# A change to a kernel

A Trainium2 kernel in raw Bass. Each change is traced through the code before it is run; then its result is given, and at the end why.

## The inputs

From the reference program:

~~~python
D_MODEL = 2048
BATCH = 1
SEQ = 256
DEPTH = 2
N_MEM = 256
EPS = 1e-6
N_EVEN = (DEPTH + 1) // 2
N_ODD = DEPTH // 2
SB_HEADS = 4
SB_HEAD_DIM = 256
SB_WIDTH = SB_HEADS * SB_HEAD_DIM
SB_BLOCK = 128
SB_MASK_VALUE = -1e4
POOL_WINDOWS = (2, 4, 8, 16)
POOL_GROUPS = len(POOL_WINDOWS)
POOL_WIDTH = D_MODEL - SB_WIDTH
POOL_GROUP_DIM = POOL_WIDTH // POOL_GROUPS
EVEN_IN = 3 * SB_WIDTH + POOL_WIDTH
GLA_HEADS = 4
GLA_KEY_DIM = D_MODEL // 2
GLA_VAL_DIM = D_MODEL
GLA_HK = GLA_KEY_DIM // GLA_HEADS
GLA_HV = GLA_VAL_DIM // GLA_HEADS
GLA_GATE_RANK = 16
GLA_GATE_NORMALIZER = 16.0
GLA_CHUNK = 64
ODD_IN = 2 * GLA_KEY_DIM + 2 * GLA_VAL_DIM + GLA_GATE_RANK
X_HEADS = 4
X_HEAD_DIM = D_MODEL // X_HEADS
D_FF = -(-8 * D_MODEL // (3 * 256)) * 256
kernel_name = "stickbreak_pool_gla_hybrid_trunk"
F32 = jnp.float32
_drawn_inputs = setup_inputs
def setup_inputs(seed: int = 0) -> dict:
    key = jax.random.key(seed)
    ks = jax.random.split(key, 20)
    def nrm(k, shape, fan_in):
        return jax.random.normal(k, shape, F32) * (fan_in ** -0.5)
    D = D_MODEL
    return {
        "x": jax.random.normal(ks[0], (BATCH, SEQ, D), F32),
        "mem": jax.random.normal(ks[1], (BATCH, N_MEM, D), F32),
        "norms": 1.0 + 0.1 * jax.random.normal(ks[2], (DEPTH, 6, D), F32),
        "mem_norm": 1.0 + 0.1 * jax.random.normal(ks[3], (D,), F32),
        "even_w_in": nrm(ks[4], (N_EVEN, D, EVEN_IN), D),
        "pool_w": nrm(ks[5], (N_EVEN, POOL_GROUPS, POOL_GROUP_DIM, POOL_GROUP_DIM), POOL_GROUP_DIM),
        "pool_scale": 1.0 + 0.1 * jax.random.normal(ks[6], (N_EVEN, POOL_WIDTH), F32),
        "even_w_out": nrm(ks[7], (N_EVEN, D, D), D),
        "odd_w_in": nrm(ks[8], (N_ODD, D, ODD_IN), D),
        "gla_gate_w": nrm(ks[9], (N_ODD, GLA_GATE_RANK, GLA_KEY_DIM), GLA_GATE_RANK),
        "gla_gate_b": 0.1 * jax.random.normal(ks[10], (N_ODD, GLA_KEY_DIM), F32),
        "gla_gnorm": 1.0 + 0.1 * jax.random.normal(ks[11], (N_ODD, GLA_HV), F32),
        "odd_w_out": nrm(ks[12], (N_ODD, GLA_VAL_DIM, D), GLA_VAL_DIM),
        "xattn_wq": nrm(ks[13], (DEPTH, D, D), D),
        "xattn_wk": nrm(ks[14], (DEPTH, D, D), D),
        "xattn_wv": nrm(ks[15], (DEPTH, D, D), D),
        "xattn_wo": nrm(ks[16], (DEPTH, D, D), D),
        "ffn_w_gate": nrm(ks[17], (DEPTH, D, D_FF), D),
        "ffn_w_up": nrm(ks[18], (DEPTH, D, D_FF), D),
        "ffn_w_down": nrm(ks[19], (DEPTH, D_FF, D), D_FF),
    }
def setup_inputs(seed=0):
    import zlib
    import numpy as np
    out = dict(_drawn_inputs(seed))
    spreads = {}
    factors = {}
    for name, (base, spread) in spreads.items():
        noise = np.random.default_rng([zlib.crc32(name.encode()), seed]).standard_normal(out[name].shape)
        drawn = base * np.exp(spread * noise) if base else spread * noise
        out[name] = __import__('jax').numpy.asarray(drawn.astype(out[name].dtype))
    for name, factor in factors.items():
        out[name] = (out[name] * factor).astype(out[name].dtype)
    return out
~~~

## The kernel

This version passes the check below. Parts that the changes do not touch are left out, as marked.

~~~python
from collections import namedtuple
from contextlib import ExitStack
import concourse.bass as bass
from concourse import mybir
F32 = mybir.dt.float32
F32R = mybir.dt.float32r
ALU = mybir.AluOpType
ACT = mybir.ActivationFunctionType
AX_X = mybir.AxisListType.X
P = 128
NB = 512
EPS = 1e-6
MASKED = -1e4
CHUNK = 2048
W_SLOTS = 4
HALF = CHUNK // 2
WIDE = 5
WORK = 4
# ... lines 19 to 21 left out
def build(nc, x, mem, norms, mem_norm, even_w_in, pool_w, pool_scale, even_w_out, odd_w_in, gate_w,
          gate_b, gnorm, odd_w_out, wq, wk, wv, wo, w_gate, w_up, w_down, out):
    T, D = x.shape
    MT = T // P
    KT = D // P
    FF = w_gate.shape[2]
    FT = FF // P
    LAYERS = norms.shape[0]
    SBH, SBD = 4, 256
    SBW = SBH * SBD
    GH, GK, GV, CH = 4, 256, 512, 64
    NCH = T // CH
    RANK = gate_w.shape[0]
    XH, XD = 4, D // 4
    assert (T, D, MT, KT, LAYERS) == (256, 2048, 2, 16, 2) and FF % NB == 0
    plan = {}
# ... lines 38 to 40 left out
    def stage(name, seven=(), rounds=0, rows=0, taken=True):
        pl = plan[name] = dict(at, strips=[])
# ... lines 43 to 57 left out
            slot_free.append((0, 2 * (at["c"] + k + 1)))
        at["c"] += rows
        at["n"] += rows
        at["a"] += 1 if rows else 0
# ... lines 62 to 72 stand in the diff
            stage("sb_qk", (False, True), rounds=2)
            stage("sb_z", rounds=1)
            stage("sb_vu", (True, True))
            stage("sb_sum", rounds=1)
            stage("sb_pv", rounds=1)
            stage("pool_mean", rounds=1)
            stage("pool_map", rounds=1)
        else:
            stage("gla_qk", (False, True), rounds=2)
# ... lines 82 to 88 stand in the diff
            stage("gla_t", rounds=2)
        stage(f"mix_out{l}", (False, False))
        stage(f"pre_x{l}", rounds=2)
        stage(f"xq{l}", (False, True), rounds=2)
        stage(f"x_s{l}", rounds=1)
# ... lines 94 to 101 left out
    SUM_STAGES = ["mk0", "sb_qk", "xq0", "gu0", "gla_qk", "xq1", "gu1"]
    def strip_of(name, i=0):
        return plan[name]["strips"][i]
# ... lines 105 to 108 left out
    with ExitStack() as ctx:
# ... lines 110 to 121 left out
        KB = 1024
# ... lines 123 to 131 left out
        nat = sb("nat", [2, MT, NB])
# ... lines 133 to 148 left out
        qx = place("qx", [KT, T], F32, area)
        px = place("px", [XH, MT, T], F32, area + 48 * KB)
        pxt = px
        qk = place("qk", [KT, T], F32, area)
        vu = place("vu", [MT, D], F32, area + 16 * KB)
        zs = place("zs", [SBH, 384], F32, area + 32 * KB)
        sp_t = place("sp_t", [SBH, 384], F32, area + 38 * KB)
        band = place("band", [4, MT, T], F32, area + 44 * KB)
        pooled = place("pooled", [8, T], F32, area)
        pw = place("pw", [4, 2, 256], F32, area + 8 * KB)
        gv = place("gv", [MT, D], F32, area + 16 * KB)
# ... lines 160 to 175 left out
        ident = sb("ident", [P])
        tri = sb("tri", [P])
        ones = sb("ones", [P])
        vec_rows = sb("vec_rows", [P])
        vec = sb("vec", [16])
# ... lines 181 to 196 left out
        ps = ctx.enter_context(nc.psum_tensor("ps", [P, 8, NB], F32))
# ... lines 198 to 201 left out
        snap = sem("snap")
# ... lines 203 to 212 left out
        w_used = sem("w_used")
        m0_done = sem("m0_done")
        bank_free = [sem(f"bank_free{i}") for i in range(8)]
        work_full = [None] * WORK + [sem(f"work_full{i}") for i in range(WORK, 8)]
# ... lines 217 to 221 left out
        kv_out = [sem(f"kv_out{i}") for i in range(2 * LAYERS)]
        kv_in = sem("kv_in")
        small_in = sem("small_in")
# ... lines 225 to 229 left out
        consts_done = sem("consts_done")
        vec_done = sem("vec_done")
# ... lines 232 to 240 left out
        z_done = sem("z_done")
        z_masked = sem("z_masked")
        l_done = sem("l_done")
        sp_done = sem("sp_done")
# ... lines 245 to 262 left out
        band_done = sem("band_done")
# ... lines 264 to 268 left out
            def then(ins):
                n[0] += 1
                ins.then_inc(s, 1)
                eng.wait_ge(s, n[0])
# ... lines 273 to 306 left out
                    strips("sb_qk", even_w_in)
# ... lines 308 to 310 left out
                    strips("gla_qk", odd_w_in)
                    strips("gla_v", odd_w_in, 2 * GH * GK)
# ... lines 313 to 456 left out
        def _(act):
            then = stepper(act, act_step)
# ... lines 459 to 471 left out
            def split_halves(st, s):
# ... lines 473 to 475 left out
                for h in range(2):
                    part = slice(h * HALF, (h + 1) * HALF)
                    nc.scalar.activation(w_hi[:, c % W_SLOTS, part], src[:, part], ACT.Copy).then_inc(hi_done, 1)
            nothing = lambda: None
            def lead(st, before_1=nothing, before_3=nothing):
                if st.g is None:
                    split(st, 0)
                    before_1()
                    split(st, 1)
                    split(st, 2)
                    before_3()
                    split(st, 3)
                    return
                hi(st.c, landed(st.n + B11))
                before_1()
                act.wait_ge(add_done, 4 * st.g + 1)
                hi(st.c + 1, w_sum[:, (st.c + 1) % W_SLOTS, :])
                act.wait_ge(add_done, 4 * st.g + 3)
                hi(st.c + 2, wide[(st.n + B11) % WIDE][:])
                before_3()
                hi(st.c + 3, landed(st.n + B21))
            def rest8(st, before_5=nothing, before_7=nothing):
                split(st, 4)
                before_5()
                split(st, 5)
                split(st, 6)
                before_7()
                split(st, 7)
            def rest11(st, q_sb, p5_sb, reuse=(), before_5=nothing, before_9=nothing):
# ... lines 505 to 540 left out
            def token_hi(name):
                s_sum, s_hi, _ = sums_of(name)
                act.wait_ge(sums_done, SUM_STAGES.index(name) + 1)
                nc.scalar.activation(s_hi[:], s_sum[:], ACT.Copy).then_inc(sums_hi, 1)
# ... lines 545 to 547 left out
            def round_transposes(name, m):
                pl = plan[name]
                for b in range(4):
                    act.wait_ge(work_full[WORK + b], pl["rf"] + m + 1)
                    nc.scalar.activation(
                        act_hi[:, 4 * b:4 * b + 4, m * P:(m + 1) * P],
                        ps[:, WORK + b, :].rearrange("p (k t) -> p k t", t=P), ACT.Copy).then_inc(hi_ev, 1)
            def take_m0(st, q, dst, func=ACT.Copy, reuse=()):
                def run():
                    act.wait_ge(m0_done, st.a + q + 1)
                    for free in reuse:
# ... lines 559 to 565 stand in the diff
                        def run():
                            b = WORK + 2 * q
                            act.wait_ge(work_full[b], pl["rf"] + i + 1)
                            nc.scalar.activation(dst[:, 8 * i + 4 * q:8 * i + 4 * q + 2, :],
                                                 ps[:, b, :].rearrange("p (k t) -> p k t", t=T), ACT.Copy)\
                                .then_inc(bank_free[b], 1)
                        return run
                    def reuse(q, i=i):
# ... lines 574 to 592 stand in the diff
                for b, part in banks:
                    banks_squared[0] += 1
                    act.wait_ge(y_scaled, banks_squared[0])
                    bank = ps[:, b, :]
                    nc.scalar.activation(bank, bank, ACT.Square, accum_out=ssq_part[:, m, part:part + 1])\
# ... lines 598 to 652 left out
            for l in range(LAYERS):
# ... lines 654 to 656 left out
                take_k = transposed(f"mk{l}", kx, mv[0])
                def store_k():
# ... lines 659 to 661 left out
                    act.dma_start(kv_dram[l, 0], kx[:].rearrange("p k t -> p (k t)")).then_inc(kv_out[2 * l], 16)
                if l:
                    act.wait_ge(kv_out[2 * l - 1], 16)
# ... lines 665 to 667 left out
                    act.wait_ge(bank_free[b], mv[1].u + 2)
                act.dma_start(kv_dram[l, 1], vx[:].rearrange("p m n -> p (m n)")).then_inc(kv_out[2 * l + 1], 16)
            for l in range(LAYERS):
                if l == 0:
# ... lines 672 to 692 stand in the diff
                    round_tiles("sb_pv", [(WORK + h, 0) for h in range(SBH)], 0, 8)
                    pl = plan["pool_mean"]
                    for b in (4, 6):
                        act.wait_ge(work_full[b], pl["rf"] + 1)
# ... lines 697 to 699 left out
                    act.wait_ge(vec_done, 1)
                    round_tiles("pool_map", [(WORK + g, 0) for g in range(4)], 8, 8, scale=vec[:, 0:8])
                else:
                    def gate_rank():
                        act.wait_ge(gate_in, 16 * 2)
                        nc.scalar.activation(gw_hi[:], gw_raw[:], ACT.Copy).then_inc(gw_done, 1)
                    v_strips, r_strips = plan["gla_v"]["strips"], plan["gla_r"]["strips"]
                    transposed("gla_qk", qk, v_strips[0], gate_rank)()
                    pl = plan["gla_g"]
                    for t in range(8):
                        b, j = WORK + t // 2, t % 2
                        act.wait_ge(work_full[b], pl["rf"] + 1)
# ... lines 712 to 716 left out
                    nc.scalar.activation(gb[:], gb[:], ACT.Ln, bias=1.0).then_inc(g_done, 1)
# ... lines 718 to 720 left out
                    nc.scalar.activation(ki[:], gla_e[:], ACT.Exp, scale=-s16).then_inc(e_done, 1)
                    def exp_state():
                        act.wait_ge(e_used, 1)
                        nc.scalar.activation(gla_e[:], gla_e[:], ACT.Exp, scale=s16).then_inc(e_done, 1)
                        nc.scalar.activation(dec[:], gb[:, :, :, CH - 1], ACT.Exp, scale=s16).then_inc(e_done, 1)
# ... lines 726 to 732 stand in the diff
                    for h in range(GH):
                        act.wait_ge(work_full[WORK + h], pl["rf"] + 1)
                        nc.scalar.activation(gla_sc[:, h, 0, :], ps[:, WORK + h, 0:T], ACT.Copy)\
                            .then_inc(sc_raw, 1)
                        nc.scalar.activation(gla_sc[:, h, 1, P:T], ps[:, WORK + h, T + P:2 * T], ACT.Copy)\
                            .then_inc(sc_raw, 1)
                        act.wait_ge(sc_raw, 2 * h + 2)
                        act.sem_inc(bank_free[WORK + h], 1)
# ... lines 741 to 743 left out
                    for m in range(MT):
                        act.wait_ge(bank_free[2 + m], r0.u + 2)
                        nc.scalar.activation(gr[:, m, NB:2 * NB], gr[:, m, NB:2 * NB], ACT.Silu).then_inc(r_done, 1)
# ... lines 747 to 754 left out
                    def silu_r(q):
                        def run():
                            for m in range(MT):
                                if m == 0:
                                    act.wait_ge(m0_done, r1.a + q + 1)
                                else:
                                    act.wait_ge(w_used, r1.c + 4 * q + 4 + W_SLOTS)
                                col = (2 + q) * NB
                                nc.scalar.activation(gr[:, m, col:col + NB], ps[:, 2 * q + m, :], ACT.Silu)\
                                    .then_inc(bank_free[2 * q + m], 1)
                        return run
                    rest8(r1, before_7=silu_r(0))
                    lead(strip_of("mix_out1"), before_3=silu_r(1))
# ... lines 768 to 774 stand in the diff
                        act.wait_ge(max_done, k + 1)
                        nc.scalar.activation(px[:, h, m, :], ps[:, WORK + h, m * T:(m + 1) * T], ACT.Exp,
                                             bias=xmax[:, h, m:m + 1], scale=XD ** -0.5,
                                             accum_out=xden[:, h, m:m + 1]).then_inc(exp_done, 1)
                    act.wait_ge(exp_done, (l * XH + h) * MT + 2)
                    act.sem_inc(bank_free[WORK + h], 1)
                pl = plan[f"x_pt{l}"]
                for b in (4, 6):
                    act.wait_ge(work_full[7], pl["rf"] + 1)
                    act.wait_ge(work_full[b], pl["rf"] + 1)
# ... lines 785 to 790 left out
                gu = pl["strips"]
                def silu(i):
                    for m in range(MT):
                        if m == 0:
                            act.wait_ge(m0_done, gu[i].a + 1)
                        elif i == 0:
                            act.wait_ge(w_used, gu[i].c + 4 + W_SLOTS)
                        else:
                            act.wait_ge(w_used, gu[i].c + 9 + W_SLOTS)
                        if i < 2:
                            act.wait_ge(bank_free[2 + m], gu[i].u + 1)
                        else:
                            act.wait_ge(prod_done, l * 2 * (STRIPS - 1) + 2 * (i - 2) + m + 1)
                        nc.scalar.activation(nat[:, 1, m, :], ps[:, m, :], ACT.Silu).then_inc(bank_free[m], 1)
                def take_mid(i):
                    for b in range(WORK, 8):
                        act.wait_ge(work_full[b], pl["rf"] + i + 1)
# ... lines 808 to 815 stand in the diff
                           before_9=lambda: take_mid(i - 1))
                    if i < STRIPS - 1:
                        lead(gu[i + 1], lambda: silu(i))
                down = plan[f"down{l}"]
                jit0 = l * FT
                def jit(s):
                    act.wait_ge(w_used, down["c"] + s + 1)
                    nc.scalar.activation(act_hi[:, s % 4, :], mid[:, s, :], ACT.Copy).then_inc(jit_hi, 1)
                act.wait_ge(w_used, gu[STRIPS - 1].c + 1 + W_SLOTS)
                for s in range(4):
                    nc.scalar.activation(act_hi[:, s, :], mid[:, s, :], ACT.Copy).then_inc(jit_hi, 1)
# ... lines 827 to 839 left out
        def _(dve):
            then = stepper(dve, dve_step)
            def src_of(n):
                return wide[n % WIDE][:]
            def split(st, s, halves=None):
# ... lines 845 to 849 left out
                for h in halves:
                    part = slice(h * HALF, (h + 1) * HALF)
# ... lines 852 to 859 left out
            def add(out, a, b):
# ... lines 861 to 863 left out
            nothing = lambda: None
            def lead(st, before_1=nothing, before_3=nothing):
# ... lines 866 to 890 left out
            def rest8(st, before_5=nothing, before_7=nothing):
                split(st, 4)
                before_5()
                split(st, 5)
                split(st, 6)
                before_7()
                split(st, 7)
            def rest11(st, before_5=nothing, before_7=nothing):
                c, g = st.c, st.g
                b11, b12, b22, b21 = (src_of(st.n + k) for k in range(4))
                dve.wait_ge(add_done, 4 * g + 3)
                add(b21, b11, b21)
                lo(c + 4, b12)
                before_5()
                lo(c + 5, b22)
                lo(c + 6, b21)
                before_7()
                for j in range(7, SUMMED):
                    lo(c + j, src_of(st.n + j - 3))
            def right_banks(st, dsts):
                dve.wait_ge(snap, 5 * st.g + 5)
                for m in range(MT):
                    if m == 0:
                        dve.wait_ge(m0_done, st.a + 2)
                    else:
                        dve.wait_ge(w_used, st.c + SUMMED + W_SLOTS)
                    nc.vector.tensor_tensor(dsts[m], ps[:, 2 + m, :], dsts[m], ALU.add).then_inc(bank_free[2 + m], 1)
            def token_adds(name, free=()):
                s_sum = sums_of(name)[0]
                for f in free:
                    dve.wait_ge(*f)
                for t, (k, m) in enumerate(((0, 0), (4, 0), (4, 1), (0, 1))):
                    part = (slice(None), slice(k, k + 4), slice(m * P, (m + 1) * P))
                    ins = nc.vector.tensor_tensor(s_sum[:, t, :, :], act_hi[part].bitcast(F32),
                                                  act_lo[part].bitcast(F32), ALU.add)
                then(ins)
                for t, a, b in ((2, 3, 2), (3, 3, 0), (0, 0, 2)):
                    then(nc.vector.tensor_tensor(s_sum[:, t, :, :], s_sum[:, a, :, :], s_sum[:, b, :, :],
                                                 ALU.subtract))
                nc.vector.tensor_tensor(s_sum[:, 1, :, :], s_sum[:, 1, :, :], s_sum[:, 0, :, :], ALU.subtract)\
                    .then_inc(sums_done, 1)
            def token_lo(name):
                s_sum, s_hi, s_lo = sums_of(name)
                dve.wait_ge(sums_hi, SUM_STAGES.index(name) + 1)
                nc.vector.tensor_tensor(s_lo[:], s_sum[:], s_hi[:].bitcast(F32), ALU.subtract)\
                    .then_inc(sums_ready, 1)
            def token_free(name):
                if name == "sb_qk":
                    return ((w_used, sums_used("mv1", 1)),)
                if name in ("gu0", "gla_qk", "gu1"):
                    return ((x_kept, 16 * (1 + ("gu0", "gla_qk", "gu1").index(name))),)
                return ()
# ... lines 943 to 974 left out
            def take_m1(st, q, dst, reuse=()):
                def run():
                    dve.wait_ge(w_used, st.c + 4 * q + 4 + W_SLOTS)
                    for free in reuse:
# ... lines 979 to 985 stand in the diff
                        def run():
                            b = WORK + 2 * q + 1
                            dve.wait_ge(work_full[b], pl["rf"] + i + 1)
                            nc.vector.tensor_copy(dst[:, 8 * i + 4 * q + 2:8 * i + 4 * q + 4, :],
# ... lines 990 to 1015 stand in the diff
            def x_update(m):
                nc.vector.scalar_tensor_tensor(out=xres[:, m, :], in0=y[:, m, :], scalar=rstd[:, m:m + 1],
                                               in1=xres[:, m, :], op0=ALU.mult, op1=ALU.add).then_inc(x_done, 1)
            def turn(st, last, ready, freed, nxt, x_ready=()):
# ... lines 1020 to 1055 left out
            def output(name, st_next, nxt, x_ready=()):
                strips = plan[name]["strips"]
                gain_ready()
                def scale(i, q):
                    def run():
                        for m in range(MT):
                            if m == 0:
                                dve.wait_ge(m0_done, strips[i].a + q + 1)
                            else:
                                dve.wait_ge(w_used, strips[i].c + 4 * q + 4 + W_SLOTS)
                            scale_bank(2 * q + m, m, (2 * i + q) * NB)
# ... lines 1067 to 1074 left out
            def rest_tiles(name, banks, first_tile, scale=None):
                e0 = hi_ev_at[name]
                for k, b in enumerate(banks):
# ... lines 1078 to 1083 left out
                    else:
                        for j in range(2):
                            t = 2 * k + j
                            dve.wait_ge(hi_ev, e0 + 2 * k + 2)
                            ins = nc.vector.scalar_tensor_tensor(
                                out=act_lo[:, first_tile + t, :], in0=ps[:, b, j * T:(j + 1) * T],
                                scalar=scale[:, t:t + 1], in1=act_hi[:, first_tile + t, :].bitcast(F32),
# ... lines 1091 to 1096 stand in the diff
            normed(0, memx, pre_gain)
            split(first, 0, (0, 1))
            rest_transposes("mem_norm", 0)
# ... lines 1100 to 1111 left out
            for l in range(LAYERS):
                if l:
                    dve.wait_ge(kv_out[2 * l - 2], 16)
                mv = plan[f"mv{l}"]["strips"]
                take_k = transposed(f"mk{l}", kx, mv[0])
                if l:
# ... lines 1118 to 1142 stand in the diff
                        nc.vector.tensor_tensor(zs[:, h, :], zs[:, h, :], ps[:, WORK + h, 0:384], ALU.subtract)\
                            .then_inc(w_log, 1)
                        dve.wait_ge(w_log, h + 1)
                        dve.sem_inc(bank_free[WORK + h], 1)
# ... lines 1147 to 1149 left out
                    for b in (5, 7):
                        dve.wait_ge(work_full[b], pl["rf"] + 1)
# ... lines 1152 to 1155 left out
                else:
# ... lines 1157 to 1160 left out
                    v_strips, r_strips = plan["gla_v"]["strips"], plan["gla_r"]["strips"]
                    take_k = transposed("gla_qk", qk, v_strips[0], gate_rank)
# ... lines 1163 to 1195 left out
                    def state_gates():
# ... lines 1197 to 1199 left out
                    def chunk_forms():
# ... lines 1201 to 1209 left out
                    def decayed_queries():
                        then(nc.vector.tensor_tensor(dec3[:].unsqueeze(2), dec[:, :, 1:2], dec[:, :, 2:3],
                                                     ALU.mult))
                        q4 = qk[:, 0:8, :].rearrange("p k (c t) -> p k c t", t=CH)
                        for j, (cq, d) in enumerate(((2, dec[:, :, 1:2]), (3, dec[:, :, 2:3]),
                                                     (3, dec3[:].unsqueeze(2)))):
# ... lines 1216 to 1222 stand in the diff
                    pl = plan["gla_o"]
                    for h in range(GH):
                        for m in range(MT):
                            b = WORK + 2 * (h % 2) + m
                            dve.wait_ge(work_full[b], pl["rf"] + h // 2 + 1)
# ... lines 1228 to 1235 left out
                    for h in range(GH):
                        for m in range(MT):
                            cols = slice(h * GV, (h + 1) * GV)
                            ins = nc.vector.scalar_tensor_tensor(
# ... lines 1240 to 1242 left out
                    def times_gate(cols, banks):
                        def run():
                            dve.wait_ge(gnorm_used, 1)
                            for b in banks:
                                dve.wait_ge(bank_free[b], r1.u + 2)
                            for m in range(MT):
                                nc.vector.tensor_tensor(y[:, m, cols], y[:, m, cols], gr[:, m, cols], ALU.mult)\
                                    .then_inc(o_done, 1)
                        return run
                    dve.wait_ge(r_done, MT)
                    rest8(r1, before_7=times_gate(slice(0, 3 * NB), (0, 1)))
                    lead(strip_of("mix_out1"), before_3=times_gate(slice(3 * NB, 4 * NB), (2, 3)))
# ... lines 1255 to 1261 stand in the diff
                        dve.wait_ge(work_full[WORK + h], pl["rf"] + 1)
                        then(nc.vector.tensor_reduce(xden[:, h, :],
                                                     ps[:, WORK + h, :].rearrange("p (m t) -> p m t", t=T),
                                                     AX_X, ALU.max))
# ... lines 1266 to 1282 left out
                gu = pl["strips"]
                def times_up():
                    for m in range(MT):
                        dve.wait_ge(bank_free[m], gu[0].u + 2)
                        if m == 0:
                            dve.wait_ge(m0_done, gu[0].a + 2)
                        else:
                            dve.wait_ge(w_used, gu[0].c + 8 + W_SLOTS)
                        nc.vector.tensor_tensor(nat[:, 0, m, :], ps[:, 2 + m, :], nat[:, 1, m, :], ALU.mult)\
                            .then_inc(bank_free[2 + m], 1)
                def gather(i):
                    right_banks(gu[i], (q_sb[:], p5_sb[:]))
                    dve.wait_ge(work_full[7], pl["rf"] + i)
                    for m, part in enumerate((q_sb, p5_sb)):
                        dve.wait_ge(bank_free[m], gu[i].u + 2)
# ... lines 1298 to 1306 stand in the diff
                        lead(gu[i + 1], before_3=lambda: gather(i))
                down = plan[f"down{l}"]
                jit0 = l * FT
                def jit(s):
                    dve.wait_ge(jit_hi, jit0 + s + 1)
                    nc.vector.tensor_tensor(act_lo[:, s % 4, :], mid[:, s, :], act_hi[:, s % 4, :].bitcast(F32),
                                            ALU.subtract).then_inc(jit_done, 1)
# ... lines 1314 to 1331 left out
        def _(pe):
# ... lines 1333 to 1335 left out
            def mm(dst, lhs, rhs, start=True, stop=True, loose=False):
                return nc.tensor.matmul(dst, lhs, rhs, start=start, stop=stop, skip_group_check=loose)
            def skip(b, pl, k=0):
                pe.wait_ge(bank_free[b], pl["r"] + k + 1)
                pe.sem_inc(bank_free[b], 1)
                pe.sem_inc(work_full[b], 1)
            def emptied(b, pl, k=0):
                pe.wait_ge(bank_free[b], pl["r"] + k + 1)
# ... lines 1344 to 1367 left out
            def quad(st, q, after_first=None):
                c, use = st.c + 4 * q, st.u + 1
                for m in range(MT):
                    pe.wait_ge(bank_free[2 * q + m], use)
                for s in range(4):
                    pe.wait_ge(lo_done, 2 * (c + s + 1))
                    if s == 1 and after_first is not None:
                        after_first()
                    order = [(k, m) for k in range(4) for m in range(MT)] if s < 3 else \
                        [(k, m) for m in range(MT) for k in range(4)]
                    for k, m in order:
                        last = mms(4 * s + k, m, (c + s) % W_SLOTS, k, ps[:, 2 * q + m, :])
                        if s == 3 and k == 3 and m == 0:
                            last.then_inc(m0_done, 1)
                    last.then_inc(w_used, 1)
# ... lines 1383 to 1390 left out
            def tokens(k, m):
                part = (slice(None), slice(k, k + 4), slice(m * P, (m + 1) * P))
                return act_hi[part], act_lo[part]
            def strip11(st, name, after_0=None, after_3=None, after_9=None):
# ... lines 1395 to 1436 left out
            def transposes(name, ready_sem, n0):
                pl = plan[name]
                def run(m):
                    pe.wait_ge(ready_sem, n0 + m + 1)
                    for b in range(4):
                        emptied(WORK + b, pl, m)
                        for k in range(4):
                            ins = nc.tensor.transpose(ps[:, WORK + b, k * P:(k + 1) * P],
                                                      y[:, m, (4 * b + k) * P:(4 * b + k + 1) * P], ident[:])
                        ins.then_inc(work_full[WORK + b], 1)
# ... lines 1447 to 1451 left out
                quad_by_tile(pl["strips"][0], 0, ready, transposes(source, ready_sem, n0))
            def transposed(name, source=None, sums_at=None, after_first=None):
                pl = plan[name]
                for i, st in enumerate(pl["strips"]):
                    def turned(q, i=i):
                        return lambda: transpose_quad(i, pl, q)
                    if st.g is None:
                        opening(name, source, h_done, 2 * NORMS.index(source))
                        quad(st, 1, turned(0))
                    else:
                        strip11(st, sums_at, after_0=after_first, after_9=turned(0))
                    after_first = turned(1)
                return after_first
            def output(name, opened=False):
                first, second = plan[name]["strips"]
                if not opened:
                    quad(first, 0)
                quad(first, 1)
                quad(second, 0)
                quad_by_tile(second, 1)
# ... lines 1472 to 1477 stand in the diff
                mv = plan[f"mv{l}"]["strips"]
# ... lines 1479 to 1504 stand in the diff
                        b = WORK + h
                        emptied(b, pl)
                        mm(ps[:, b, 0:P], tri[:], sp_t[:, h, 0:P])
                        mm(ps[:, b, P:T], tri[:], sp_t[:, h, P:T], True, False)
                        mm(ps[:, b, P:T], ones[:], sp_t[:, h, T:384], False, True)
                        mm(ps[:, b, T:384], tri[:], sp_t[:, h, T:384]).then_inc(work_full[b], 1)
# ... lines 1511 to 1546 left out
                else:
                    rest = transposed("gla_qk", "pre_mix1", "gla_qk")
                    pl = plan["gla_a"]
                    pe.wait_ge(gw_done, 2)
                    for m in range(MT):
                        emptied(WORK + m, pl)
                        for kt in range(KT):
                            tok = slice(m * P, (m + 1) * P)
                            dst = ps[:, WORK + m, 0:RANK]
# ... lines 1556 to 1572 left out
                    for b in range(WORK, 8):
                        emptied(b, pl)
                    for t in range(8):
                        b, j = WORK + t // 2, t % 2
# ... lines 1577 to 1584 stand in the diff
                    for h in range(GH):
                        b = WORK + h
                        emptied(b, pl)
                        for ck in range(NCH):
                            for cq in range(2 * (ck // 2), NCH):
                                rows = slice(CH * (ck % 2), CH * (ck % 2 + 1))
                                col = (ck // 2) * T + cq * CH
# ... lines 1592 to 1654 left out
                gu = pu["strips"]
# ... lines 1656 to 1731 left out
~~~

## The check

Each version is built for the chip and then run in the instruction-level simulator with its race detector on. The run must end, and the outputs must be finite and agree with the reference within bounds. A version can fail by a data race, a semaphore race, a deadlock, NaN or inf, wrong values, a read of memory that it has not written, or a refusal by the build. The simulator fills memory that was never written with NaN and refuses most reads of bytes that still belong to an earlier tile.

## Change 1, to the kernel above

~~~diff
--- before.py
+++ after.py
@@ -62,11 +62,11 @@
         at["u"] += 1 if rows else 0
         at["r"] += (rounds if taken else 0) + (1 if rows else 0)
         at["rf"] += rounds
+    stage("vec", rounds=1)
     stage("mem_norm", rounds=2)
     for l in range(LAYERS):
         stage(f"mk{l}", (l > 0, True), rounds=2)
         stage(f"mv{l}", (True, True))
-    stage("vec", rounds=1)
     for l in range(LAYERS):
         stage(f"pre_mix{l}", rounds=2)
         if l == 0:
@@ -82,7 +82,7 @@
             stage("gla_a", rounds=1)
             stage("gla_at", rounds=1)
             stage("gla_g", rounds=1)
-            stage("gla_v", (True, True))
+            stage("gla_v", (False, True))
             stage("gla_s", rounds=1)
             stage("gla_r", (True, False))
             stage("gla_o", rounds=GH // 2)
@@ -559,7 +559,19 @@
                         act.wait_ge(*free)
                     nc.scalar.activation(dst, ps[:, 2 * q, :], func).then_inc(bank_free[2 * q], 1)
                 return run
-            def transposed(name, dst, nxt, before_5=nothing):
+            def take_both(st, q, reuse=()):
+                def run():
+                    for m in range(MT):
+                        if m == 0:
+                            act.wait_ge(m0_done, st.a + q + 1)
+                            for free in reuse:
+                                act.wait_ge(*free)
+                        else:
+                            act.wait_ge(w_used, st.c + 4 * q + 4 + W_SLOTS)
+                        nc.scalar.activation(nat[:, q, m, :], ps[:, 2 * q + m, :], ACT.Copy)\
+                            .then_inc(bank_free[2 * q + m], 1)
+                return run
+            def transposed(name, dst, nxt, before_5=nothing, closes=False):
                 pl = plan[name]
                 for i, st in enumerate(pl["strips"]):
                     def take_t(q, i=i):
@@ -574,19 +586,22 @@
                         return ((work_full[WORK + 2 * q + 1], pl["rf"] + i),) if pl["rf"] + i else ()
                     nx = pl["strips"][i + 1] if i == 0 else nxt
                     if st.g is None:
-                        rest8(st, before_5, take_m0(st, 0, nat[:, 0, 0, :], reuse=reuse(0)))
-                        if i == 0 and name in SUM_STAGES:
-                            token_hi(name)
-                        lead(nx, take_t(0), take_m0(st, 1, nat[:, 1, 0, :], reuse=reuse(1)))
+                        rest8(st, before_5, take_both(st, 0, reuse(0)))
+                        lead(nx, lambda: (token_hi(name), take_t(0)()), take_both(st, 1, reuse(1)))
                     else:
                         rest11(st, nat[:, 1, 0, :], nat[:, 1, 1, :], reuse(1), before_5)
                         lead(nx, lambda: left_banks(st, (nat[:, 0, 0, :], nat[:, 0, 1, :]), free=reuse(0)),
-                             take_t(0))
+                             (lambda: (take_t(0)(), take_t(1)())) if closes and i == 1 else take_t(0))
                     before_5 = take_t(1)
                 return before_5
-            def natural(st, dst, col, nxt, before_5=nothing):
+            def natural(st, dst, col, nxt, before_5=nothing, before_1=nothing, before_9=nothing, at_end=nothing):
                 left, right = slice(col, col + NB), slice(col + NB, col + 2 * NB)
-                rest11(st, dst[:, 0, right], dst[:, 1, right], (), before_5)
+                if st.g is None:
+                    rest8(st, before_5, take_m0(st, 0, dst[:, 0, left]))
+                    lead(nxt, before_1, take_m0(st, 1, dst[:, 0, right]))
+                    return
+                rest11(st, dst[:, 0, right], dst[:, 1, right], (), before_5, before_9)
+                at_end()
                 lead(nxt, lambda: left_banks(st, (dst[:, 0, left], dst[:, 1, left])))
             banks_squared = [0]
             def square_banks(banks, m):
@@ -672,21 +687,22 @@
                     for m in range(MT):
                         round_transposes("pre_mix0", m)
                     vu_strips = plan["sb_vu"]["strips"]
-                    transposed("sb_qk", qk, vu_strips[0])()
-                    pl = plan["sb_z"]
-                    for s_kv in kv_out:
-                        act.wait_ge(s_kv, 16)
-                    for h in range(SBH):
-                        act.wait_ge(work_full[WORK + h], pl["rf"] + 1)
-                        nc.scalar.activation(zs[:, h, :], ps[:, WORK + h, 0:384], ACT.Copy, scale=SBD ** -0.5)\
-                            .then_inc(z_done, 1)
-                        act.wait_ge(z_done, h + 1)
-                        act.sem_inc(bank_free[WORK + h], 1)
-                    act.wait_ge(z_masked, 2)
-                    then(nc.scalar.activation(sp_t[:], zs[:], ACT.Abs))
-                    then(nc.scalar.activation(sp_t[:], sp_t[:], ACT.Exp, scale=-1.0))
-                    nc.scalar.activation(sp_t[:], sp_t[:], ACT.Ln, bias=1.0).then_inc(l_done, 1)
-                    natural(vu_strips[0], vu, 0, vu_strips[1])
+                    take_k = transposed("sb_qk", qk, vu_strips[0])
+                    def scores():
+                        for s_kv in kv_out:
+                            act.wait_ge(s_kv, 16)
+                        for h in range(SBH):
+                            act.wait_ge(work_full[WORK + h], plan["sb_z"]["rf"] + 1)
+                            nc.scalar.activation(zs[:, h, :], ps[:, WORK + h, 0:384], ACT.Copy, scale=SBD ** -0.5)\
+                                .then_inc(z_done, 1)
+                            act.wait_ge(z_done, h + 1)
+                            act.sem_inc(bank_free[WORK + h], 1)
+                    def soft_plus():
+                        act.wait_ge(z_masked, 2)
+                        then(nc.scalar.activation(sp_t[:], zs[:], ACT.Abs))
+                        then(nc.scalar.activation(sp_t[:], sp_t[:], ACT.Exp, scale=-1.0))
+                        nc.scalar.activation(sp_t[:], sp_t[:], ACT.Ln, bias=1.0).then_inc(l_done, 1)
+                    natural(vu_strips[0], vu, 0, vu_strips[1], take_k, before_9=scores, at_end=soft_plus)
                     act.wait_ge(w_log, SBH)
                     nc.scalar.activation(zs[:], zs[:], ACT.Exp).then_inc(w_done, 1)
                     natural(vu_strips[1], vu, 2 * NB, strip_of("mix_out0"))
@@ -726,7 +742,7 @@
                     def exp_query():
                         act.wait_ge(e_used, 2)
                         nc.scalar.activation(gla_e[:], gb[:], ACT.Exp, scale=s16).then_inc(e_done, 1)
-                    natural(v_strips[0], gv, 0, v_strips[1], exp_state)
+                    natural(v_strips[0], gv, 0, v_strips[1], before_1=exp_state)
                     natural(v_strips[1], gv, 2 * NB, r_strips[0], exp_query)
                     pl = plan["gla_s"]
                     act.wait_ge(e_used, 3)
@@ -768,7 +784,7 @@
                     for m in range(MT):
                         round_transposes("gla_t", m)
                 output(f"mix_out{l}", strip_of(f"xq{l}"), f"pre_x{l}")
-                transposed(f"xq{l}", qx, strip_of(f"x_out{l}"))()
+                transposed(f"xq{l}", qx, strip_of(f"x_out{l}"), closes=True)
                 for h in range(XH):
                     for m in range(MT):
                         k = (l * XH + h) * MT + m
@@ -808,8 +824,7 @@
                     nc.scalar.activation(mid[:, 4 * i:4 * i + 4, :], ps[:, WORK:8, 0:T], ACT.Copy)\
                         .then_inc(mid_taken, 1)
                 rest8(gu[0], before_7=lambda: silu(0))
-                token_hi(f"gu{l}")
-                lead(gu[1])
+                lead(gu[1], lambda: token_hi(f"gu{l}"))
                 for i in range(1, STRIPS):
                     taken = l * 2 * (STRIPS - 1) + 2 * (i - 1)
                     rest11(gu[i], q_sb[:], p5_sb[:], ((prod_done, taken),) if taken else (),
@@ -979,7 +994,7 @@
                         dve.wait_ge(*free)
                     nc.vector.tensor_copy(dst, ps[:, 2 * q + 1, :]).then_inc(bank_free[2 * q + 1], 1)
                 return run
-            def transposed(name, dst, nxt, before_5=nothing, before_last=nothing):
+            def transposed(name, dst, nxt, before_5=nothing, closes=False):
                 pl = plan[name]
                 for i, st in enumerate(pl["strips"]):
                     def take_t(q, i=i):
@@ -990,26 +1005,26 @@
                                                   ps[:, b, :].rearrange("p (k t) -> p k t", t=T))\
                                 .then_inc(bank_free[b], 1)
                         return run
-                    def reuse(q, i=i):
-                        return ((work_full[WORK + 2 * q + 1], pl["rf"] + i),) if pl["rf"] + i else ()
                     nx = pl["strips"][i + 1] if i == 0 else nxt
                     if st.g is None:
-                        own = take_m1(st, 0, nat[:, 0, 1, :], reuse(0))
-                        if i == 0 and name in SUM_STAGES:
-                            rest8(st, before_5, lambda: (token_adds(name, token_free(name)), own()))
-                            token_lo(name)
-                        else:
-                            rest8(st, before_5, own)
-                        lead(nx, take_t(0), take_m1(st, 1, nat[:, 1, 1, :], reuse(1)))
+                        rest8(st, before_5)
+                        token_adds(name, token_free(name))
+                        lead(nx, lambda: (token_lo(name), take_t(0)()))
                     else:
                         rest11(st, before_5)
-                        lead(nx, nothing, lambda: (right_banks(st, (nat[:, 1, 0, :], nat[:, 1, 1, :])), take_t(0)()))
+                        lead(nx, nothing, lambda: (right_banks(st, (nat[:, 1, 0, :], nat[:, 1, 1, :])), take_t(0)(),
+                                                   take_t(1)() if closes and i == 1 else None))
                     before_5 = take_t(1)
                 return before_5
-            def natural(st, dst, col, nxt, before_5=nothing, before_7=nothing):
+            def natural(st, dst, col, nxt, before_5=nothing, before_7=nothing, before_1=nothing, at_end=nothing):
                 right = slice(col + NB, col + 2 * NB)
+                if st.g is None:
+                    rest8(st, before_5, take_m1(st, 0, dst[:, 1, col:col + NB]))
+                    lead(nxt, before_1, take_m1(st, 1, dst[:, 1, right]))
+                    at_end()
+                    return
                 rest11(st, before_5, before_7)
-                lead(nxt, nothing, lambda: right_banks(st, (dst[:, 0, right], dst[:, 1, right])))
+                lead(nxt, before_1, lambda: right_banks(st, (dst[:, 0, right], dst[:, 1, right])))
             def scale_bank(b, m, col):
                 cols = slice(col, col + NB)
                 nc.vector.tensor_tensor(y[:, m, cols], ps[:, b, :], gain[:, cols], ALU.mult).then_inc(y_scaled, 1)
@@ -1091,6 +1106,10 @@
                                 op0=ALU.mult, op1=ALU.subtract)
                         ins.then_inc(bank_free[b], 1)
             first = strip_of("mk0")
+            dve.wait_ge(work_full[4], plan["vec"]["rf"] + 1)
+            nc.vector.tensor_copy(vec[:], ps[:, 4, 0:16]).then_inc(vec_done, 1)
+            dve.wait_ge(vec_done, 1)
+            dve.sem_inc(bank_free[4], 1)
             gain_ready(1)
             x_root(0)
             root_ready()
@@ -1118,25 +1137,23 @@
                     dve.wait_ge(kv_out[2 * l - 1], 16)
                 natural(mv[0], vx, 0, mv[1], take_k)
                 natural(mv[1], vx, 2 * NB, strip_of("mk1" if l == 0 else "sb_qk"))
-            dve.wait_ge(work_full[4], plan["vec"]["rf"] + 1)
-            nc.vector.tensor_copy(vec[:], ps[:, 4, 0:16]).then_inc(vec_done, 1)
-            dve.wait_ge(vec_done, 1)
-            dve.sem_inc(bank_free[4], 1)
             for l in range(LAYERS):
                 if l == 0:
                     for m in range(MT):
                         rest_transposes("pre_mix0", m)
                     vu_strips = plan["sb_vu"]["strips"]
-                    transposed("sb_qk", qk, vu_strips[0])()
-                    dve.wait_ge(l_done, 1)
-                    nc.vector.scalar_tensor_tensor(out=sp_t[:], in0=zs[:], scalar=0.0, in1=sp_t[:],
-                                                   op0=ALU.max, op1=ALU.add).then_inc(sp_done, 1)
-                    dve.wait_ge(consts_done, 8)
-                    for k in range(MT):
-                        nc.vector.tensor_tensor(band[:, :, k, k * P:(k + 1) * P], band[:, :, k, k * P:(k + 1) * P],
-                                                ident[:].unsqueeze(1).broadcast_to([P, 4, P]), ALU.subtract)\
-                            .then_inc(band_done, 1)
-                    natural(vu_strips[0], vu, 0, vu_strips[1])
+                    take_k = transposed("sb_qk", qk, vu_strips[0])
+                    def band_less_one():
+                        dve.wait_ge(consts_done, 8)
+                        for k in range(MT):
+                            part = band[:, :, k, k * P:(k + 1) * P]
+                            nc.vector.tensor_tensor(part, part, ident[:].unsqueeze(1).broadcast_to([P, 4, P]),
+                                                    ALU.subtract).then_inc(band_done, 1)
+                    def soft_plus():
+                        dve.wait_ge(l_done, 1)
+                        nc.vector.scalar_tensor_tensor(out=sp_t[:], in0=zs[:], scalar=0.0, in1=sp_t[:],
+                                                       op0=ALU.max, op1=ALU.add).then_inc(sp_done, 1)
+                    natural(vu_strips[0], vu, 0, vu_strips[1], take_k, band_less_one, soft_plus)
                     pl = plan["sb_sum"]
                     for h in range(SBH):
                         dve.wait_ge(work_full[WORK + h], pl["rf"] + 1)
@@ -1216,7 +1233,7 @@
                             ins = nc.vector.tensor_tensor(qd[:, j, :, :], q4[:, :, cq, :],
                                                           d.broadcast_to([P, 8, CH]), ALU.mult)
                         ins.then_inc(e_used, 1)
-                    natural(v_strips[0], gv, 0, v_strips[1], state_gates, chunk_forms)
+                    natural(v_strips[0], gv, 0, v_strips[1], before_1=state_gates, at_end=chunk_forms)
                     natural(v_strips[1], gv, 2 * NB, r_strips[0], state_queries, decayed_queries)
                     r0, r1 = r_strips
                     natural(r0, gr, 0, r1)
@@ -1255,7 +1272,7 @@
                     for m in range(MT):
                         rest_transposes("gla_t", m)
                 output(f"mix_out{l}", strip_of(f"xq{l}"), f"pre_x{l}", ((x_again, 16) if l == 0 else (x_back, 32),))
-                transposed(f"xq{l}", qx, strip_of(f"x_out{l}"))()
+                transposed(f"xq{l}", qx, strip_of(f"x_out{l}"), closes=True)
                 pl = plan[f"x_s{l}"]
                 for h in range(XH + 1):
                     if h < XH:
@@ -1298,9 +1315,9 @@
                         dve.wait_ge(bank_free[2 + m], gu[i].u + 2)
                         nc.vector.tensor_tensor(nat[:, 0, m, :], part[:], nat[:, 1, m, :], ALU.mult)\
                             .then_inc(prod_done, 1)
-                rest8(gu[0], before_7=lambda: token_adds(f"gu{l}", token_free(f"gu{l}")))
-                token_lo(f"gu{l}")
-                lead(gu[1], before_3=times_up)
+                rest8(gu[0])
+                token_adds(f"gu{l}", token_free(f"gu{l}"))
+                lead(gu[1], lambda: token_lo(f"gu{l}"), times_up)
                 for i in range(1, STRIPS):
                     rest11(gu[i])
                     if i < STRIPS - 1:
@@ -1472,6 +1489,11 @@
             def act_ready(name, rounds):
                 pe.wait_ge(bank_free[7], plan[name]["r"] + rounds + 1)
             pe.wait_ge(consts_done, 4)
+            pe.wait_ge(small_in, 32)
+            emptied(4, plan["vec"])
+            mm(ps[:, 4, 0:16], vec_rows[0:16, :], ident[0:16, 0:16]).then_inc(work_full[4], 1)
+            for b in (5, 6, 7):
+                skip(b, plan["vec"])
             rest = None
             for l in range(LAYERS):
                 rest = transposed(f"mk{l}", "mem_norm", "mk0", rest)
@@ -1479,26 +1501,21 @@
                 strip11(mv[0], "mk0", after_0=rest)
                 strip11(mv[1], "mk0")
                 rest = None
-            pe.wait_ge(small_in, 32)
-            emptied(4, plan["vec"])
-            mm(ps[:, 4, 0:16], vec_rows[0:16, :], ident[0:16, 0:16]).then_inc(work_full[4], 1)
-            for b in (5, 6, 7):
-                skip(b, plan["vec"])
             for l in range(LAYERS):
                 if l == 0:
-                    transposed("sb_qk", "pre_mix0", "sb_qk")()
-                    pl = plan["sb_z"]
-                    for b in range(WORK, 8):
-                        emptied(b, pl)
-                    for h in range(SBH):
-                        b = WORK + h
-                        for dst, q_from, k_tile in ((slice(0, T), 0, 0), (slice(T, 384), P, 1)):
-                            for d in range(2):
-                                ins = mm(ps[:, b, dst], qk[:, 8 + 2 * h + d, k_tile * P:(k_tile + 1) * P],
-                                         qk[:, 2 * h + d, q_from:T], d == 0, d == 1)
-                        ins.then_inc(work_full[b], 1)
+                    rest = transposed("sb_qk", "pre_mix0", "sb_qk")
+                    def scores():
+                        for b in range(WORK, 8):
+                            emptied(b, plan["sb_z"])
+                        for h in range(SBH):
+                            b = WORK + h
+                            for dst, q_from, k_tile in ((slice(0, T), 0, 0), (slice(T, 384), P, 1)):
+                                for d in range(2):
+                                    ins = mm(ps[:, b, dst], qk[:, 8 + 2 * h + d, k_tile * P:(k_tile + 1) * P],
+                                             qk[:, 2 * h + d, q_from:T], d == 0, d == 1)
+                            ins.then_inc(work_full[b], 1)
                     vu_strips = plan["sb_vu"]["strips"]
-                    strip11(vu_strips[0], "sb_qk")
+                    strip11(vu_strips[0], "sb_qk", after_0=rest, after_3=scores)
                     pl = plan["sb_sum"]
                     pe.wait_ge(sp_done, 1)
                     for h in range(SBH):
@@ -1577,8 +1594,10 @@
                         ins = mm(ps[:, b, j * T:(j + 1) * T], gate_w_sb[0:RANK, t * P:(t + 1) * P], a_t[0:RANK, :])
                         if j:
                             ins.then_inc(work_full[b], 1)
-                    for st in plan["gla_v"]["strips"]:
-                        strip11(st, "gla_qk")
+                    v0, v1 = plan["gla_v"]["strips"]
+                    quad(v0, 0)
+                    quad(v0, 1)
+                    strip11(v1, "gla_qk")
                     pl = plan["gla_s"]
                     pe.wait_ge(e_used, 3)
                     decayed = {(0, 2): 0, (1, 3): 1, (0, 3): 2}
~~~

### Trace

1. Hunks in order.
- Plan: `stage("vec", rounds=1)` moves before `mem_norm`; `gla_v` becomes `(False, True)`.
- ACT: `take_both` evacuates banks 0/1 or 2/3 into `nat`. `token_hi` moves into the next `lead`. `closes` adds `take_t(1)`. `natural` gains a `g is None` branch and hooks.
- ACT `sb_qk`: the last `take_t(1)` becomes `before_5` of `vu_strips[0]`. The z copies with the `kv_out` waits become `before_9`, and `soft_plus` becomes `at_end`.
- ACT `gla_v`, `xq` and `gu`: hooks move.
- DVE: `transposed` stops taking banks 1/3 of plain strips; token adds come after `rest8`. `natural` is extended. The vec copy goes to the front. `band_less_one`, `soft_plus`, the gla hooks and the gu hooks move.
- PE: the vec matmul goes first, scores become `after_3`, and v0 becomes two quads.

2. vec. PE waits `consts_done` 4 and `small_in` 32, runs `emptied(4, plan["vec"])`, raises `work_full[4]`, and skips banks 5, 6, 7. DVE waits `plan["vec"]["rf"] + 1` = 1 if counters start at zero, copies `ps[:, 4, 0:16]`, then raises `bank_free[4]`. All four banks advance one round, and `mem_norm` starts with both counters one higher because `stage` adds `rounds` to `r` and `rf`. The matmul writes one bank and DVE reads it after the semaphore. Later readers still use `act.wait_ge(vec_done, 1)`. The issuer of `small_in` is left out.

3. Do all plain strips in `transposed` have a SUM_STAGES name? mk0, sb_qk, gla_qk, xq0 and xq1 are `(False, True)`; mk1 is `(True, True)`. So `g is None` occurs only at i = 0 of listed names, and dropping the `if` changes nothing.

4. `take_both(st, 0)` at `before_7`: m = 0 waits `m0_done >= st.a + 1`, m = 1 waits `w_used >= st.c + 8`, which means slots c..c+3 consumed. It raises `bank_free[0]` and `[1]` once each, the same count as `take_m0` and `take_m1` together. PE's `turned(0)` sits in quad 1 at s = 1. ACT reaches `before_7` after splits 5 and 6, whose slots 1 and 2 were freed in quad 0, so no cycle arises. `take_both(st, 1)` waits `w_used >= c + 12`; its preceding hi of slot 2 needs c+6 consumed, which PE reaches after the first transposes. PE's next `after_0` then finds banks 2 and 3 raised. The `reuse` wait on `work_full[WORK + 2q + 1]` covers both m halves of `nat[:, q]`, since that bank is transposed last. Closed.

5. Token hooks. ACT `before_1` waits `sums_done`, which DVE raises before its `lead`. DVE `token_lo` waits `sums_hi`, raised in ACT's `before_1` before the `add_done` wait. No cycle is visible; DVE's `lead` body is left out. For gu, `lead(gu[1], lambda: token_hi(...))` pairs the same way.

6. `closes` on xq: DVE runs `right_banks`, then `take_t(0)`, then `take_t(1)`. PE's last transposes need `bank_free[2]` and `[3]`, raised by that `right_banks` just before. ACT's left banks were raised in `before_1`. Banks 6 and 7 fill before their readers. This closes on the counts, with PE's xq call itself left out.

7. gla_v: v0 takes m = 0 on ACT (banks 0, 2) and m = 1 on DVE (1, 3), each bank once per use. `exp_state` waits `e_used` 1, from DVE hooks beginning with `state_gates`, also at `before_1`; hi of the next strip's first slot precedes both. PE runs `quad(v0, 0)`, `quad(v0, 1)`, `strip11(v1)`, matching the plan's split. `state_gates` and `chunk_forms` are partly left out; no fault shows.

8. sb_z order. PE step 0 of vu0, then `rest` transposes, then at `after_3` `emptied` on 4..7. ACT and DVE release banks 6 and 7 at `before_5`; their slot 4 needs only slot 0 consumed. ACT `before_9` then reads `work_full`. DVE's `soft_plus` is the positional `before_1`, waiting `l_done`, which ACT raises in `at_end` before its `lead`. No deadlock.

9. What did the removed block order? Before, ACT ran `for s_kv in kv_out: act.wait_ge(s_kv, 16)` ahead of both the z copies and `natural(vu_strips[0], ...)`. Now `rest11(st, dst[:, 0, right], dst[:, 1, right], (), before_5, before_9)` receives `vu[:, 0, 512:1024]` and `vu[:, 1, 512:1024]` as its snapshot targets, and the waits run only at `before_9`. Who else used those bytes?

10. `vu` lies at area+16 KiB, 2 × 2048 × 4 = 16 KiB, to +32. `zs` runs from +32 to +38. `qx` fills 0..16 and `px` starts at +48. The hole 16..48 is 32 KiB, exactly `kx` (16) plus `vx` (16), both live with `qx` and `px` in cross attention. Their placement lines are left out, but the old wait on every `kv_out` before `zs` fits that layout. Under either order of the two, `vu` covers a tensor whose layer-1 store is one of `kv_out[2]`, `kv_out[3]`.

11. Do other waits cover that store? ACT issued `act.dma_start(kv_dram[l, 0], kx...)`, and issue is not completion: the Trainium skill's DMA page says only the full semaphore count says the transfer is done. In the mk/mv loop the printed waits at l = 1 are `kv_out[1]` on ACT and `kv_out[0]`, `kv_out[1]` on DVE, layer 0's. `transposed("sb_qk", ...)` has none, `take_k` none, and `reuse` is `()`. DVE's own vu writes follow `l_done`, hence the waits. Its `band_less_one` waits `consts_done` 8 at `before_7`, which might carry a `kv_out` wait from the left-out builder of `band`, but it reaches ACT only through later `lo` products.

12. When does ACT write the targets? `rest11`'s body is left out. DVE needs five snaps before `right_banks`, and the parameter names `q_sb`, `p5_sb` suggest copies of intermediate products in mid-strip, before step 9. Then ACT writes `vu` while no semaphore orders the layer-1 store's read of the same bytes. Bytes would likely be right in time, but a race detector reports the missing order.

13. Weighing. Bank counts, sum tokens, vec, xq and gla_v close on printed lines. The open place is the snapshot write into `vu`, now ahead of the `kv_out` waits. It depends on an inferred placement and snapshot time, both well supported. The forecast is a data race between the K/V store and ACT's vu write, with a pass the main alternative.

Verdict before the run: it fails with a data race (chance of passing: 42 in 100).

### Result

The version failed with a data race.

~~~text
RaceCondition: Single-core race (core 0)
WRITE(vu_78) without proper synchronization with prior op READ(kx_73) that updates kv_out2 to 16, but this WRITE only waited on kv_out2 >= 0. The prior op is SDMA packets on HWDGE queue of Activation (qActDynamicHW) engines 0,1,2,3,4,5,6,7,8,9,10,11,12,13,14,15 (#7 on engine 0).
Prior Instruction I-1756 : ACT DMACopy wait:S[bank_free7]>=8 out=[dt.float32@kv_scratch_set+1048576:[[4096, 128], [1, 4096]]] in=[dt.float32@kx_73_set:[[4096, 128], [1, 4096]]] queue=qActDynamicHW mode=Copy oob_is_err=True cce_op=AluOpType.bypass single_packet=False ant_dge_precooked=True  update:S[kv_out2]+=16
Current Instruction I-1923 : ACT Activation wait:S[w_used]>=110 out=[dt.float32@vu_78_set+2560:[[4096, 128], [1, 512]]] in=[dt.float32@ps_set+1024:[[4096, 128], [1, 512]], 0, 1, 0] func=ActivationFunctionType.Copy  update:S[snap]++1
~~~

## Trying a fix

Steps 9 to 12 found it: ACT I-1923 writes `vu_78` while I-1756, the layer-1 `kx_73` store, is held only by `kv_out2 >= 0`. A repair must place the `kv_out` waits ahead of `rest11`, whose snapshot writes come before `before_9`.

~~~diff
--- before.py
+++ after.py
@@ -689,7 +689,7 @@
                     vu_strips = plan["sb_vu"]["strips"]
                     take_k = transposed("sb_qk", qk, vu_strips[0])
+                    for s_kv in kv_out:
+                        act.wait_ge(s_kv, 16)
                     def scores():
-                        for s_kv in kv_out:
-                            act.wait_ge(s_kv, 16)
                         for h in range(SBH):
                             act.wait_ge(work_full[WORK + h], plan["sb_z"]["rf"] + 1)
~~~

ACT now waits for 16 on every `kv_out` before `natural` on the first vu strip, so its `vu`, `zs` and `sp_t` writes follow both layer-1 stores. DVE's `vu` writes follow through `snap`. The stores were issued earlier in ACT's own order and need nothing later, so no cycle and no new count arise. The remaining risk is a second fault past I-1923: the earlier `band_less_one`, the moved scores or the gla hooks, whose bodies are partly left out. Chance of passing: 77 in 100.

The patched version passed the check.

The run confirms that `kv_out` waits ahead of `natural` remove the race, and that no second fault showed in the simulator; the patched version was not run on a chip. The patch cures the fault and keeps the moved scores. It gives up the overlap of the first part of `rest11` with any unfinished store. It is the snapshot write in I-1923, not the store, that had waited only on `kv_out2 >= 0`. The try's "must" is also wider than the rule: each store has only to be waited for before the first write that lands on its bytes. Waiting on `kv_out[2]` alone there, with the loop kept in `scores`, would be enough if `vu` does not overlap `vx`, whose placement is left out; it was not run.

## Why change 1 failed

The deciding rule is in the Trainium skill's DMA page: only the full semaphore count shows that a DMA has finished; that ACT issued the store before its later write does not show it. Before the change the `kv_out` loop stood on ACT ahead of the whole `natural(vu_strips[0], ...)` call, and so protected its snapshots too.

A chip has the same unordered read and write, so the stored K could be corrupted. Much work separates the two, so the store has likely finished by then (not run).

The trace in hindsight. Steps 9 to 12 decided it, and they hold: the removed block's waits, then the snapshot targets now ahead of them.

Step 10 inferred the placement of `kx` and `vx`, and step 12 the snapshot time; the lines that fix both are left out. The message settles that `vu` overlaps `kx` and that the snapshot precedes the waits. It does not settle the exact offsets of `kx` and `vx`.

Step 11 left open whether `consts_done` carries a `kv_out` wait to ACT; the message shows that none reached this write. The patched version leaves the vec, token, `closes` and `gla_v` edits untouched and passes with them together; no run tested any of them alone.

To carry over. When a block that holds DMA completion waits is moved into a callback inside a longer routine, list every access that the routine makes before the callback, snapshots included. Check whether any writes bytes that the DMA may still read, or touches bytes that it may still write, with no other wait to order the two.
